# A change to a kernel

A Trainium2 kernel in Tile. Each change is traced through the code before it is run; then its result is given, and at the end why.

## The inputs

From the reference program:

~~~python
D_MODEL = 2048
BATCH = 1
SEQ = 512
DEPTH = 1
DEC_BATCH = 1
DEC_SEQ = 64
PAST_LEN = 512
CHUNK = 64
N_HEADS = 8
HEAD_DIM = 128
ATTN_W = N_HEADS * HEAD_DIM
CONV_GROUPS = 8
CONV_CH = D_MODEL - ATTN_W
CONV_WIDTH = 3
IN_COLS = 3 * ATTN_W + 3 * CONV_CH
D_FF = ((8 * D_MODEL + 3 * 256 - 1) // (3 * 256)) * 256
QBLOCK = 128
EPS = 1e-6
kernel_name = "stick_breaking_shortconv_hybrid_stream_step"
_drawn_inputs = setup_inputs
def setup_inputs(seed: int = 0) -> dict:
    key = jax.random.key(seed)
    ks = jax.random.split(key, 20)
    f32 = jnp.float32
    nrm = lambda k, shape, s: jax.random.normal(k, shape, f32) * s
    return {
        "x_prompt": nrm(ks[0], (BATCH, SEQ, D_MODEL), 1.0),
        "x_sample": nrm(ks[1], (DEC_BATCH, DEC_SEQ, D_MODEL), 1.0),
        "cache_k": nrm(ks[2], (DEPTH, DEC_BATCH, PAST_LEN, N_HEADS, HEAD_DIM), 1.0),
        "cache_v": nrm(ks[3], (DEPTH, DEC_BATCH, PAST_LEN, N_HEADS, HEAD_DIM), 1.0),
        "state_conv": nrm(ks[4], (DEPTH, DEC_BATCH, CONV_WIDTH - 1, CONV_CH), 1.0),
        "g_norm1": 1.0 + nrm(ks[5], (DEPTH, D_MODEL), 0.01),
        "w_in": nrm(ks[6], (DEPTH, D_MODEL, IN_COLS), D_MODEL ** -0.5),
        "g_q": 1.0 + nrm(ks[7], (DEPTH, HEAD_DIM), 0.01),
        "g_k": 1.0 + nrm(ks[8], (DEPTH, HEAD_DIM), 0.01),
        "conv_w": nrm(ks[9], (DEPTH, CONV_WIDTH, CONV_CH), CONV_WIDTH ** -0.5),
        "g_attn_out": 1.0 + nrm(ks[10], (DEPTH, ATTN_W), 0.01),
        "g_conv_out": 1.0 + nrm(ks[11], (DEPTH, CONV_CH), 0.01),
        "w_out": nrm(ks[12], (DEPTH, D_MODEL, D_MODEL), D_MODEL ** -0.5),
        "g_norm2": 1.0 + nrm(ks[13], (DEPTH, D_MODEL), 0.01),
        "w_gate": nrm(ks[14], (DEPTH, D_MODEL, D_FF), D_MODEL ** -0.5),
        "w_up": nrm(ks[15], (DEPTH, D_MODEL, D_FF), D_MODEL ** -0.5),
        "w_down": nrm(ks[16], (DEPTH, D_FF, D_MODEL), D_FF ** -0.5),
    }
def setup_inputs(seed=0):
    import zlib
    import numpy as np
    out = dict(_drawn_inputs(seed))
    spreads = {}
    factors = {'g_norm1': 3.739,
     'g_q': 8.0,
     'g_k': 5.404,
     'g_attn_out': 47.129,
     'g_conv_out': 43.536,
     'g_norm2': 31.593,
     'state_conv': 3.977}
    for name, (base, spread) in spreads.items():
        noise = np.random.default_rng([zlib.crc32(name.encode()), seed]).standard_normal(out[name].shape)
        drawn = base * np.exp(spread * noise) if base else spread * noise
        out[name] = __import__('jax').numpy.asarray(drawn.astype(out[name].dtype))
    for name, factor in factors.items():
        out[name] = (out[name] * factor).astype(out[name].dtype)
    return out
~~~

## The kernel

This version passes the check below. Parts that the changes do not touch are left out, as marked.

~~~python
import heapq
import math
from contextlib import ExitStack
import concourse.bass as bass
import concourse.tile as tile
from concourse import mybir
from concourse.masks import make_identity
from concourse._compat import with_exitstack
F32 = mybir.dt.float32
F32R = mybir.dt.float32r
AF = mybir.ActivationFunctionType
ALU = mybir.AluOpType
PSUM = bass.MemoryType.PSUM
P = 128
TP = 512
TS = 64
T = TP + TS
HALF = T // 2
# ... lines 19 to 23 left out
NG = 8
# ... lines 25 to 33 left out
DC = D // 256
SLOTS = 7
FORMS = 7
STD = 2
# ... lines 38 to 44 left out
def down_calls():
    done, calls, gone = [0] * DC, [], 0
    for d, a, b in DOWN:
        assert done[d] == a and b <= gone + SLOTS
        done[d] = b
        calls.append([p + SLOTS for p in range(gone, min(done)) if p + SLOTS < NFP])
        gone = min(done)
# ... lines 52 to 80 left out
):
# ... lines 82 to 93 left out
    tmp = ctx.enter_context(tc.tile_pool(name="tmp", bufs=2, side="left"))
# ... lines 95 to 98 left out
    acon = tc.alloc_tile_pool(name="acon", bufs=1, side="left")
# ... lines 100 to 138 left out
    def weight_parts(raw, hi, lo, a, b, lo_eng):
        nc.scalar.copy(out=hi[:, a:b], in_=raw[:, a:b])
# ... lines 141 to 175 left out
    def split(hi, lo, src, lo_eng=None):
        nc.scalar.copy(out=hi, in_=src)
        (lo_eng or nc.vector).tensor_tensor(out=lo, in0=src, in1=hi.bitcast(F32), op=ALU.subtract)
    def parts(name):
        t = tmp.tile([P, 2, HALF], F32R, tag="hl", name=name)
# ... lines 181 to 201 left out
    nc.vector.tensor_scalar(out=mneg, in0=m01, scalar1=-NEG, scalar2=NEG, op0=ALU.mult, op1=ALU.add)
# ... lines 203 to 207 left out
    nc.vector.tensor_scalar(out=sneg, in0=s01, scalar1=-NEG, scalar2=NEG, op0=ALU.mult, op1=ALU.add)
    ps_z = tc.alloc_tile_pool(name="ps_z", bufs=1, space=PSUM)
    def misc(name):
        return ps_z.tile([P, 512], F32, tag="misc", name=name, bufs=2)
# ... lines 212 to 224 left out
    def turn_vectors():
        ps = misc("ps_vec")
# ... lines 227 to 262 left out
    def turn_samples(c):
        k0, k1 = SCH[c]
        pss = misc(f"psx_s{c}")
# ... lines 266 to 268 left out
    def turn_x(kt, c, k, sc, pss):
# ... lines 270 to 274 left out
        elif kt < KD - 1:
            st = hpool.tile([P, T], F32, tag="st", name=f"st{kt}", bufs=7)
        else:
            st = rpool.tile([P, T], F32, tag="R", name=f"st{kt}", bufs=2)
        nc.scalar.copy(out=st[:, :TP], in_=psx)
        ks_ = kt - SCH[sc][0]
        nc.scalar.copy(out=st[:, TP:], in_=pss[:, ks_ * TS : (ks_ + 1) * TS])
        stores.append((kt, st))
        st = st.rearrange("p (i t) -> p i t", i=2)
# ... lines 284 to 291 left out
    def square(c, i):
        src = xin[c][:, i, :] if i < 4 else xsn[c]
        r = src.shape[0]
        acc = ssx[:r, i, c : c + 1]
        if i < 4 and c >= len(XCH) - 2:
            nc.vector.scalar_tensor_tensor(out=src, in0=src, scalar=1.0, in1=src, op0=ALU.mult, op1=ALU.mult,
                                           accum_out=acc)
        else:
            nc.scalar.activation(out=src, in_=src, func=AF.Square, accum_out=acc)
    LAG = 3
    stores = []
    with tc.manual_schedule(engines={mybir.EngineType.Activation, mybir.EngineType.DVE, mybir.EngineType.SP}):
# ... lines 304 to 327 left out
        for kt in range(KD + LAG):
# ... lines 329 to 338 left out
            if kt == 0:
                psg = misc("ps_g1")
# ... lines 341 to 347 left out
            if kt == 14:
                nc.scalar.copy(out=hi1[:, :1024], in_=raws[1][:, :1024])
# ... lines 350 to 365 left out
        nc.vector.tensor_scalar(out=ssr, in0=ssr, scalar1=1.0 / D, scalar2=EPS, op0=ALU.mult, op1=ALU.add)
        rst = rpool.tile([P, 5], F32, name="rst")
        nc.gpsimd.tensor_tensor(out=rst, in0=ssr, in1=nhalf, op=ALU.pow)
    def row_scale():
        psr = misc("ps_r1")
        psr2 = misc("ps_r1s")
# ... lines 372 to 378 left out
    def rsqrt_mean(dst, src, n, width, ms=None, t=None):
        if ms is None:
            ms = tmp.tile([P, HALF], F32, tag="ms", name="ms", bufs=1)[:, :width]
            t = tmp.tile([P, HALF], F32, tag="t", name="t", bufs=1)[:, :width]
        y = tmp.tile([P, HALF], F32, tag="y", name="y")[:, :width]
        nc.vector.tensor_scalar(out=ms, in0=src, scalar1=1.0 / n, scalar2=EPS, op0=ALU.mult, op1=ALU.add)
        nc.scalar.activation(out=y, in_=ms, func=AF.Ln)
        nc.scalar.activation(out=y, in_=y, func=AF.Exp, scale=-0.5)
        nc.vector.tensor_tensor(out=t, in0=y, in1=y, op=ALU.mult)
        nc.vector.scalar_tensor_tensor(out=t, in0=t, scalar=-0.5, in1=ms, op0=ALU.mult, op1=ALU.mult)
        nc.vector.scalar_tensor_tensor(out=dst, in0=t, scalar=1.5, in1=y, op0=ALU.add, op1=ALU.mult)
    def channel_sums(src_hi, src_lo, a, b, name):
        ps = misc(name)[:, : b - a]
# ... lines 392 to 421 left out
    def add_squares(acc, src, first):
        if first:
            nc.scalar.activation(out=acc, in_=src, func=AF.Square)
        else:
            sq = tmp.tile([P, HALF], F32, tag="sq", name="sqm")
            nc.scalar.activation(out=sq, in_=src, func=AF.Square)
            nc.gpsimd.tensor_tensor(out=acc, in0=acc, in1=sq, op=ALU.add)
    turns = {}
    def put_mix(g, i, src, gcol, acc, first):
        turns["mx"] = turns.get("mx", 0) + 1
        if "mx" in bt and turns["mx"] % 3 == 0:
            t = bt["mx"]
        else:
            t = tmp.tile([P, 2, HALF], F32R, tag="hl", name="mx")
        nc.scalar.activation(out=t[:, 0], in_=src, func=AF.Copy, scale=gcol)
        add_squares(acc, src, first)
# ... lines 438 to 475 left out
    def group_scale(acc, dst, rows_of):
        four = cpool.tile([P, 2, 2, HALF], F32R, tag="uc", name="sqg")
        for i, (a, b) in enumerate(HALVES):
            sh, sl = four[:, i, 0], four[:, i, 1]
            split(sh, sl, acc[:, a:b])
            yield rows_of
            ss = channel_sums(sh, sl, a, b, "ssg")
            ms, t = (tmp.tile([P, HALF], F32, tag=tag, name=tag + "g") for tag in ("r", "sq"))
            rsqrt_mean(dst[:, a:b], ss, 8 * P, HALF, ms, t)
# ... lines 485 to 517 left out
    def norm_evac(name, gcol, dst_f, dst_hi, dst_lo, first, after=None):
        E = t1.tile([P, T], F32, tag="E", name=f"E{name}", bufs=2)
        def rest(a, b, sh, sl):
# ... lines 521 to 524 left out
            r = tmp.tile([P, HALF], F32, tag="r", name="r")
# ... lines 526 to 532 left out
        def evac(ps, a, b):
            nc.vector.tensor_tensor(out=E[:, a:b], in0=ps, in1=R1[:, a:b], op=ALU.mult)
            sq = tmp.tile([P, HALF], F32, tag="sq", name="sq")
            sh, sl = parts("sq")
            nc.scalar.activation(out=sq, in_=E[:, a:b], func=AF.Square)
            split(sh, sl, sq)
            pipe.spawn(rest(a, b, sh, sl))
        return evac
    def to_tokens(src, name, dst):
        pa = misc(f"{name}a")
# ... lines 543 to 546 left out
        pb = misc(f"{name}b")
        nc.tensor.transpose(pb[:, :P], src[:, T - P : T], ident)
        nc.scalar.copy(out=dst[:, 4, :], in_=pb[:, :P])
    def softplus(dst, ps, scratch):
# ... lines 551 to 553 left out
        nc.vector.scalar_tensor_tensor(out=dst, in0=ps, scalar=0.0, in1=scratch, op0=ALU.max, op1=ALU.add)
    kw = dict(start=False, skip_group_check=True)
    def attend(h, st):
# ... lines 557 to 573 left out
        for b in (2, 1, 0):
# ... lines 575 to 582 left out
            if b == 2:
                nc.gpsimd.tensor_tensor(out=pb[2][:, P:], in0=pb[2][:, P:], in1=pb[3], op=ALU.add)
# ... lines 585 to 587 left out
            if b == 1:
                nc.gpsimd.tensor_tensor(out=pb[1][:, P:], in0=pb[1][:, P:], in1=pb[2], op=ALU.add)
# ... lines 590 to 592 left out
        zs = misc("zs")
# ... lines 594 to 597 left out
        nc.scalar.copy(out=zc, in_=zs[:, TS : TS + 320])
# ... lines 599 to 603 left out
        def weights(b):
            for i in ((2, 3) if b == 2 else (b,)):
                nc.vector.scalar_tensor_tensor(out=zb[i][:, :P], in0=zb[i][:, :P], scalar=0.0, in1=mneg,
                                               op0=ALU.min, op1=ALU.add)
# ... lines 608 to 629 left out
        po = misc("po")
# ... lines 631 to 635 left out
        nc.scalar.copy(out=o_attn[h][:, :TP], in_=po)
# ... lines 637 to 643 left out
        for b in (2, 1, 0):
            nc.gpsimd.tensor_tensor(out=sums[:, b * TS : (b + 1) * TS], in0=sums[:, (b + 1) * TS : (b + 2) * TS],
                                    in1=sp[:, (b + 1) * TS : (b + 2) * TS], op=ALU.add)
        split(sh, sl, sp)
        yield 18
        cz = misc("cz")
# ... lines 650 to 655 left out
        nc.vector.tensor_tensor(out=ws[:, TS:], in0=cz[:, :320], in1=zc, op=ALU.add)
        nc.vector.scalar_tensor_tensor(out=ws[:, 320:], in0=ws[:, 320:], scalar=0.0, in1=sneg,
                                       op0=ALU.min, op1=ALU.add)
        nc.scalar.activation(out=ws[:, TS:], in_=ws[:, TS:], func=AF.Exp)
        yield 16
        os_ = misc("os")
# ... lines 662 to 664 left out
        nc.scalar.copy(out=o_attn[h][:, TP:], in_=os_[:, TS:P])
# ... lines 666 to 677 left out
        st.update(vtok=vtok, vh=vh, vl=vl)
    def keys_cached(st, lag):
        yield lag
        kc = misc("kc")
# ... lines 682 to 684 left out
        nc.scalar.copy(out=st["kcT"], in_=kc)
    def head(h):
        st = {}
# ... lines 688 to 721 left out
    def open_b():
        pipe.flush()
        t1.release()
        bt["pool"] = bpool = tc.alloc_tile_pool(name="bpool", bufs=1, reuse_waits="tile", side="left")
# ... lines 726 to 728 left out
        bt["acc"] = acon.tile([P, T], F32, tag="ac", name="acc_c")
# ... lines 730 to 745 left out
            nc.gpsimd.tensor_copy(u[:, TP + 2 + r : TP + 3 + r], col("st", r * NG + g))
# ... lines 747 to 751 left out
    def end_u(g):
# ... lines 753 to 756 left out
        for r in (1, 2):
            nc.vector.scalar_tensor_tensor(out=c, in0=u[:, r : UW - 2 + r], scalar=col("cw", r * NG + g), in1=c,
                                           op0=ALU.mult, op1=ALU.add)
    def put_o(g, i, t):
# ... lines 761 to 765 left out
        put_mix(g, i, t, col("gc", g), bt["acc"][:, a:b], g == 0)
    def conv_group(g):
        gates = []
        def evac_gc(ps, a, b):
            t = tmp.tile([P, HALF], F32, tag="sq", name="gcr")
# ... lines 771 to 777 left out
        def evac_gb(ps, a, b):
# ... lines 779 to 782 left out
            t = tmp.tile([P, HALF], F32, tag="y", name="gbr")
# ... lines 784 to 789 left out
    CU = [x for g in range(STD, NG, 2) for x in (("u", g), ("u", g + 1), ("b", g))]
    NCU = len(CU)
    CU += [("o", d) for d in range(DC)]
    cstart = [3 * AW + CW, 3 * AW + 2 * CW, 3 * AW, 3 * AW + P]
    cfree, cregion, cst, coper = [], {}, {}, {}
    cwanted = [(n, c) for n in range(NCU) for c in range(2)] + [(n, None) for n in range(NCU, len(CU))]
    cturn = [0]
    def call_columns(gone):
        cfree.extend(gone)
        while cwanted:
# ... lines 800 to 807 left out
            if c is None:
                d = CU[n][1]
# ... lines 810 to 814 left out
            else:
                c0 = cstart[c + 2 * (CU[n][0] == "b")] + CU[n][1] * P
# ... lines 817 to 820 left out
    def conv_prepare(n, p_):
        st, tt, m = cst.setdefault(n, {"left": 7, "gone": []}), nc.vector.tensor_tensor, NP if n < NCU else NH // 2
        gone, early = st["gone"], n < NCU
# ... lines 824 to 827 left out
        at = st["at"]
        if first_sum or not early and p_ == 6:
# ... lines 830 to 833 left out
            if not early:
                tt(out=own, in0=a21, in1=a22, op=ALU.add)
            tt(out=a21, in0=a21, in1=a11, op=ALU.subtract)
            if not early:
                tt(out=a11, in0=own, in1=a11, op=ALU.subtract)
            elif p_ == 6:
                tt(out=own, in0=a21, in1=a22, op=ALU.add)
        if not early and p_ == 3:
            tt(out=at[3], in0=at[3], in1=at[6], op=ALU.subtract)
        src = at[p_]
        cturn[0] += 1
        whl = wpool.tile([P, 2, NP, P], F32R, tag=("whi", "wlo")[cturn[0] % 2], name="whl")[:, :, :m]
        coper[n, p_] = whl
        nc.scalar.copy(out=whl[:, 0], in_=src)
        if first_sum and p_ == 7:
            tt(out=at[6], in0=at[7], in1=at[4], op=ALU.add)
        tt(out=whl[:, 1], in0=src, in1=whl[:, 0].bitcast(F32), op=ALU.subtract)
        gone.append(p_)
        if early and p_ in (6, 7) and not first_sum:
            tt(out=at[5], in0=at[6], in1=st["a11"], op=ALU.add)
            tt(out=at[3], in0=st["a12"], in1=at[6], op=ALU.subtract)
        if p_ == 4 or (p_ in (2, 6, 7) and all(q in gone for q in (2, 6, 7)) if early else p_ == 3):
            c = int(p_ == 4)
            q = cregion.pop((n, c))[0]
            if n < NCU or (n, 1 - c) not in cregion:
                call_columns([q])
    ft = {}
    def conv_frames(n, p_, j):
        if n >= NCU:
            t = ft[p_][:, j]
            return t[:, 0, :], t[:, 1, :]
        if p_ in (5, 6, 7, 4):
            q = {5: 0, 6: 1, 7: 2, 4: 3}[p_]
            t = bt[q][:, j] if q else xt[j][:, 0, 1]
            return t[:, 0, :], t[:, 1, :]
        return x_two(2 * j + (p_ > 1), int(p_ == 3))
    def conv_multiply(ps, n, p_, start):
        whl, m = coper.pop((n, p_)), NP if n < NCU else NH // 2
        for j in range(m):
            xh, xl = conv_frames(n, p_, j)
            for q, (w_, x_) in enumerate(((0, xh), (1, xh), (0, xl))):
                mm(ps, whl[:, w_, j, :], x_, start=(start and j == 0 and q == 0), stop=(j == m - 1 and q == 2),
                   skip_group_check=True)
            pipe.tick()
    def conv_run(n, p_):
        st, (kind, g) = cst[n], CU[n]
        def kept(tag):
            t = tmp.tile([P, HALF], F32, tag=tag, name="part", bufs=None if tag == "r" else 1)
            nc.scalar.copy(out=t, in_=st["y"])
            return t
        def done(c, i, ps, part=None):
            a, b = HALVES[i]
            tag = {(0, 0): "sq", (1, 1): "y"}.get((c, i), "r") if kind == "u" else "y"
            if kind == "o":
                x = x2(2 * g + c)[:, a:b]
                if part is None:
                    nc.scalar.copy(out=x, in_=ps)
                else:
                    nc.vector.tensor_tensor(out=x, in0=ps, in1=part, op=ALU.add)
                return
            t = st[c, i] = tmp.tile([P, HALF], F32, tag=tag, name="cv")
            if part is not None:
                nc.vector.tensor_tensor(out=t, in0=ps, in1=part, op=ALU.add)
                ps = t
            nc.vector.tensor_tensor(out=t, in0=ps, in1=R1[:, a:b], op=ALU.mult)
            if kind == "b":
                put_o(g + c, i, t)
            elif (1 - c, i) in st:
                if i:
                    begin_u(g)
                put_u(a, b, st[0, i], st[1, i])
        if p_ == 1:
            st["y"] = ps_pj.tile([P, HALF], F32, tag="pj", name="psy")
            conv_multiply(st["y"], n, 1, True)
            st["p1"] = kept("r" if n == NCU else "ms")
        elif p_ == 2:
            x = (misc("psx3") if n == NCU else ps_z.tile([P, 512], F32, tag="z0", name="psx2"))[:, :HALF]
            conv_multiply(x, n, 2, True)
            done(0, 0, x, st["p1"])
        elif p_ == 6:
            conv_multiply(st["y"], n, 6, False)
            st["u2"] = kept("r" if n == NCU + 1 else "t")
# ... lines 916 to 927 stand in the diff
            if kind == "u":
                end_u(g)
        st["left"] -= 1
        if not st["left"]:
            del cst[n]
    def load_forms(tile_, at, f):
        ft[f] = tile_[:, at : at + NH // 2]
        nc.sync.dma_start(out=ft[f].bitcast(F32), in_=form_dram[f - 1].rearrange("j f p t -> p j f t"))
    def open_out():
        xpool.release()
        bt["y"] = ypool = tc.alloc_tile_pool(name="ypool", bufs=1, reuse_waits="tile", side="right")
        x2t.extend(ypool.tile([P, 2, T], F32, tag=f"y{j}", name=f"x2_{j}") for j in range(NP))
        bt["m"] = tc.alloc_tile_pool(name="mpool", bufs=1, reuse_waits="tile", side="right")
        bt["mc"] = bt["m"].tile([P, 2, NG, 2, HALF], F32R, name="mixc")
        bt["R"] = rpool.tile([P, T], F32, tag="R", name="R_c", bufs=2)
        pipe.spawn(load_rest())
        pipe.spawn(state_out())
        pipe.spawn(group_scale(bt["acc"], bt["R"], 7), 7 * 28)
    def load_rest():
        for i in range(2):
            yield 80
            nc.sync.dma_start(out=bt["mc"][:, i].bitcast(F32), in_=mix_dram[i].rearrange("k f p t -> p k f t"))
    def add_x(d):
        nc.gpsimd.dma_start(out=x2t[d], in_=xt_dram[2 * d : 2 * d + 2].rearrange("k p t -> p k t"), accum_op=ALU.add)
    def state_out():
        yield 6
        pst = misc("ps_state")
        nc.tensor.transpose(pst[:32, :P], cstate.rearrange("p a r g -> p (a r g)"), ident)
        cst = rpool.tile([32, P], F32, name="cst")
        nc.scalar.copy(out=cst, in_=pst[:32, :P])
        nc.sync.dma_start(out=conv_prompt[0, 0].rearrange("r (g c) -> (r g) c", c=P), in_=cst[:16, :])
        nc.sync.dma_start(out=conv_sample[0, 0].rearrange("r (g c) -> (r g) c", c=P), in_=cst[16:, :])
    x2t = []
    def x2(kt):
        return x2t[kt // 2][:, kt % 2, :]
    for g in range(STD):
        conv_group(g)
    for j in range(NP):
        nc.sync.dma_start(out=xt[j][:, 0, 1].bitcast(F32), in_=xs_dram[0, j].rearrange("f p t -> p f t"))
    pipe.flush()
# ... lines 968 to 974 stand in the diff
            corder += [(n, 5), (n + 1, 5), (n, 4), (n, 3), (n + 1, 4), (n + 1, 3)]
        elif n == NCU + 1:
            pass
        elif n == NCU + 2:
# ... lines 979 to 985 stand in the diff
    begin = [(), (3, 4), (5,), (6, 7), (8,), (), (9,), (10, 11), (12,)]
    turn_mode = ExitStack()
    for k_, (n, p_) in enumerate(corder):
        if (n, p_) == (NCU - 1, 1):
            turn_mode.enter_context(tc.manual_schedule(engines={mybir.EngineType.SP}))
        if k_ == len(begin) - 1:
            start_mode.close()
        conv_run(n, p_)
        for q in begin[k_] if k_ < len(begin) else range(k_ + 4, min(k_ + 5, len(corder))):
            conv_prepare(*corder[q])
        if n == NCU - 1 and p_ in (6, 7, 4):
            q = {6: 1, 7: 2, 4: 3}[p_]
            t = bt["pool"].tile([P, NH, 2, HALF], F32R, tag=f"t{q}", name=f"forms{q}")
            for at, f in enumerate({1: (1, 2), 2: (6, 7), 3: (5, 3)}[q]):
                load_forms(t, 4 * at, f)
            if p_ == 7:
# ... lines 1002 to 1008 stand in the diff
        if k_ == len(corder) - 4:
            split_weight(nc.vector)
    turn_mode.close()
    ypool, mpool, mc, R_c = (bt[n] for n in ("y", "m", "mc", "R"))
    def out_proj(two, R, after=None):
        for c in range(D // 256):
            whi, wlo = next_weight()
            for j in range(2):
                kt = 2 * c + j
                for i, (a, b) in enumerate(HALVES):
                    ps = ps_pj.tile([P, HALF], F32, tag="pj", name="pjo")
                    product(ps, whi, wlo, slice(j * P, (j + 1) * P), two, 8, i)
                    t = tmp.tile([P, HALF], F32, tag="r", name="po")
                    nc.vector.tensor_tensor(out=t, in0=ps, in1=R[:, a:b], op=ALU.mult)
                    nc.vector.tensor_tensor(out=x2(kt)[:, a:b], in0=t, in1=x2(kt)[:, a:b], op=ALU.add)
                if after:
                    after(kt)
    pipe.flush()
    bt["pool"].release()
    cpool.release()
    apool.release()
    acon.release()
    h2pool = tc.alloc_tile_pool(name="h2pool", bufs=1, reuse_waits="tile", side="left")
    SB = 2 * FORMS
    h2s = [h2pool.tile([P, n * SB, HALF], F32R, tag=f"s{n}", name=f"h2_s{n}") for n in (2, 1)]
    h2z = h2pool.tile([P, 3 * KD - 3 * SB, HALF], F32R, tag="z", name="h2_z")
    places = [h2s[0][:, q, :] for q in range(2 * SB)] + [h2z[:, q, :] for q in range(6)]
    places += [h2s[1][:, q, :] for q in range(SB)]
    h2a = [(places[2 * k], places[2 * k + 1]) for k in range(KD)]
    b22s = [(places[2 * k], places[2 * k + 1]) for k in range(KD, KD + NP)]
    b12pool = tc.alloc_tile_pool(name="b12pool", bufs=1, reuse_waits="tile", side="left")
    b12h = b12pool.tile([P, NP, HALF], F32R, name="b12h")
    b12l = b12pool.tile([P, NP, HALF], F32R, name="b12l")
    acc2t = b12pool.tile([P, 2, HALF], F32, tag="acc2", name="acc2")
    acc2 = [acc2t[:, i, :] for i in range(2)]
    def h2(kt, i):
        if i == 0:
            return h2a[kt]
        return b22s[kt // 2] if kt % 2 else (b12h[:, kt // 2, :], b12l[:, kt // 2, :])
    def after_b2(kt):
        for i, (a, b) in enumerate(HALVES):
            hi, lo = h2(kt, i)
            src = x2(kt)[:, a:b]
            nc.scalar.activation(out=hi, in_=src, func=AF.Copy, scale=col("g2", kt))
            nc.vector.scalar_tensor_tensor(out=lo, in0=src, scalar=col("g2", kt), in1=hi.bitcast(F32),
                                           op0=ALU.mult, op1=ALU.subtract)
            if kt == 0:
                nc.scalar.activation(out=acc2[i], in_=src, func=AF.Square)
            else:
                sq = tmp.tile([P, HALF], F32, tag="sq", name="sq2")
                nc.scalar.activation(out=sq, in_=src, func=AF.Square)
                nc.gpsimd.tensor_tensor(out=acc2[i], in0=acc2[i], in1=sq, op=ALU.add)
        if kt % 4 == 3:
            m = kt // 4
            for k in (4 * m, 4 * m + 2):
                nc.sync.dma_start(out=x2_dram[k : k + 2].rearrange("k p t -> p k t"), in_=x2t[k // 2])
    out_proj(lambda k, i: (mc[:, i, k, 0, :], mc[:, i, k, 1, :]), R_c, after_b2)
    R2 = rpool.tile([P, T], F32, tag="R", name="R2", bufs=2)
    parts2 = []
    for i in range(2):
        sh, sl = parts("sq2")
        split(sh, sl, acc2[i])
        parts2.append((sh, sl))
    def row_scale2():
        for i, (a, b) in enumerate(HALVES):
            ss = channel_sums(*parts2[i], a, b, "ss2")
            rsqrt_mean(R2[:, a:b], ss, D, HALF)
    mpool.release()
    tpool = tc.alloc_tile_pool(name="tpool", bufs=1, reuse_waits="tile", side="right")
    t12 = tpool.tile([P, 2, NP - 1, 2, HALF], F32R, name="t12")
    t12z = tpool.tile([P, 2, 2, HALF], F32R, tag="t12z", name="t12z")
    t34 = []
    def frame_sum(p_, j, f):
        q = {5: 0, 6: 1, 7: 0, 4: 1}[p_]
        return t34[j][:, q, f, :] if p_ in (7, 4) else t12[:, q, j, f, :] if j < NP - 1 else t12z[:, q, f, :]
    turn = [0]
    def ps_tile(name):
        turn[0] += 1
        if turn[0] % 2:
            return ps_pj.tile([P, HALF], F32, tag="pj", name=name)
        return ps_z.tile([P, 512], F32, tag=f"z{turn[0] // 2 % 3}", name=name)[:, :HALF]
    def frame_sums():
        for j in range(NP):
            ev, od = x2(2 * j), x2(2 * j + 1)
            ge, go = col("g2", 2 * j), col("g2", 2 * j + 1)
            b11 = tmp.tile([P, HALF], F32, tag="ms", name="b11", bufs=1)
            b22 = tmp.tile([P, HALF], F32, tag="t", name="b22", bufs=1)
# ... lines 1096 to 1112 left out
    stage0 = [lambda: tmp.tile([P, 2, HALF], F32R, tag="hl", name="form"),
              lambda: rpool.tile([P, 2, HALF], F32R, tag="R", name="form_R", bufs=2),
              lambda: tmp.tile([P, 2, HALF], F32R, tag="hl", name="form"),
              lambda: b12pool.tile([P, 2, HALF], F32R, tag="acc2", name="form_b")]
    def put_form(fp, n, src):
        if fp == NFP - 1 and n > 3:
            t = spare.pop(0)()
        elif fp == 0 and stage0:
            t = stage0.pop(0)()
        else:
            t = tmp.tile([P, 2, HALF], F32R, tag="hl", name="form")
# ... lines 1124 to 1146 left out
            del hid[fp]
        if fp == NFP - 1 and (c, i) in ((0, 1), (1, 0)):
            if i:
                pipe.spawn(last_forms())
            return
        if (c, i) != (0, 1):
            put_form(fp, {(0, 0): 1, (1, 0): 2, (1, 1): 3}[c, i], h[c, i])
        if "t1" not in h and (0, 0) in h and (0, 1) in h:
            h["t1"] = h[0, 0]
            both(h[0, 1], h[0, 0], h["t1"])
            put_form(fp, 5, h["t1"])
        if "t2" not in h and "t1" in h and (1, 1) in h:
            both(h[0, 1], h[1, 1], h[0, 1])
            put_form(fp, 7, h[0, 1])
            h["t2"] = h[1, 1]
            both(h[1, 1], h["t1"], h["t2"])
            put_form(fp, 6, h["t2"])
        if "t2" in h and (1, 0) in h:
            both(h[1, 0], h["t2"], h[1, 0])
            put_form(fp, 4, h[1, 0])
            del hid[fp]
    def finish(kind, fp, c, i, ps, part=None):
        a, b = HALVES[i]
        if kind == "gate":
            s = gates[c, i] = tmp.tile([P, HALF], F32, tag="r" if i else "y", name="gs")
        else:
            s = tmp.tile([P, HALF], F32, tag="sq", name="ut") if c == i else h2pool.tile([P, HALF], F32, tag="hx", name="ux", bufs=2)
        if part is None:
            nc.vector.tensor_tensor(out=s, in0=ps, in1=R2[:, a:b], op=ALU.mult)
        else:
            nc.vector.tensor_tensor(out=s, in0=ps, in1=part, op=ALU.add)
            nc.vector.tensor_tensor(out=s, in0=s, in1=R2[:, a:b], op=ALU.mult)
        if kind == "gate":
            nc.scalar.activation(out=s, in_=s, func=AF.Silu)
            return
        nc.vector.tensor_tensor(out=s, in0=s, in1=gates.pop((c, i)), op=ALU.mult)
        hid.setdefault(fp, {})[c, i] = s
        put_forms(fp, c, i)
    def wide(kind, hold=None):
        pss = {}
        for kk in range(2):
            whi, wlo = next_weight()
            for i, j in ((1, 0), (1, 1), (0, 0), (0, 1)):
                if kk == 0:
                    pss[j, i] = ps_tile("pw")
                for k in range(8):
                    xh, xl = h2(8 * kk + k, i)
                    for n, (w_, x_) in enumerate(((whi, xh), (wlo, xh), (whi, xl))):
                        mm(pss[j, i], w_[:, k, j * P : (j + 1) * P], x_,
                           start=(kk == 0 and k == 0 and n == 0), stop=(kk == 1 and k == 7 and n == 2))
                    pipe.tick()
                if kk == 1:
                    finish(kind, 0, j, i, pss[j, i])
            if hold and kk == 0:
                hold()
    region = {}
    free = []
    wanted = [(0, 0), (1, 0), (0, 1), (1, 1)] + [(n, c) for n in range(2, NGU) for c in range(2)]
    wanted += [(n, None) for n in range(NGU, len(UNITS))]
    def room(n, c):
        if c is not None:
            return [h for h in free if h == ("AB"[c], n % 2)]
        if UNITS[n][3] <= 4:
            lone = [h for h in free if (h[0], 1 - h[1]) not in free]
            return (lone or free)[-1:]
        both = [[(t, 0), (t, 1)] for t in "AB" if (t, 0) in free and (t, 1) in free]
        return both[0] if both else []
    hold = []
    def load_columns(gone=(), one=False):
        free.extend(gone)
        while wanted and room(*wanted[0]) and (one or not hold):
            n, c = wanted.pop(0)
            one = False
            kind, i, a, m = UNITS[n]
            w = {"gate": w_gate, "up": w_up, "down": w_down}[kind]
            halves = room(n, c)
            for h in halves:
                free.remove(h)
            t = raw_tile[halves[0][0]]
            t = t[:, halves[0][1], :] if len(halves) == 1 else t.rearrange("p h e -> p (h e)")
# ... lines 1227 to 1233 stand in the diff
                region[n, 0], region[n, 1] = (v[:, :, :, 0, :], halves), (v[:, :, :, 1, :], ())
            else:
                region[n, c] = t.rearrange("p (j s c) -> p j s c", s=2, c=P), halves
    pipe.spawn(frame_sums(), 20)
    wide("gate", row_scale2)
    load_columns([("A", 0)])
    wide("up", lambda: load_columns([("A", 1)]))
    pipe.flush()
    b12pool.release()
    w2pool = tc.alloc_tile_pool(name="w2pool", bufs=1, reuse_waits="tile", side="left")
    raw_tile["B"] = w2pool.tile([P, 2, 2048], F32, name="raw_b")
    load_columns([("B", 0), ("B", 1)])
    slots = {}
    def frames(n, p_):
        kind, _, a, m = UNITS[n]
        if kind == "down":
            return [(slots[a + j][p_ - 1][:, 0, :], slots[a + j][p_ - 1][:, 1, :]) for j in range(m)]
        if p_ < 3:
            return h2a[p_ - 1 :: 2]
        if p_ == 3:
            return b22s
        return [(frame_sum(p_, j, 0), frame_sum(p_, j, 1)) for j in range(m)]
    NU = len(UNITS)
    order = [(0, 1), (0, 2), (1, 1), (1, 2), (0, 6), (0, 7), (0, 5), (0, 3), (0, 4), (1, 6), (1, 7), (1, 5)]
    for n in range(1, NU):
        if n == NGU - 2:
            order += [(n + 1, 1), (n + 1, 2), (n, 3), (n + 1, 6), (n + 1, 7), (n + 1, 5), (n, 4)]
            continue
        if n == NGU - 1:
            order += [(n, 3), (n, 4), (n + 1, 1), (n + 1, 2), (n + 1, 6), (n + 1, 7), (n + 1, 5)]
            continue
        if n + 1 < NU:
            order.append((n + 1, 1))
        order += [(n, 3), (n, 4)] if n + 1 < NU else [(n, 4), (n, 3)]
        if n + 1 < NU:
            order += [(n + 1, p_) for p_ in (2, 6, 7, 5)]
    unit = {}
    operand = {}
    slot_turn = [0]
    def weight_sums(n):
        st, m, tt = unit[n], UNITS[n][3], nc.vector.tensor_tensor
        st["a21"], st["a22"] = (region[n, 1][0][:, :, q, :] for q in range(2))
        st["s1"] = w2pool.tile([P, NP, P], F32, tag="s1", name="s1")[:, :m]
        tt(out=st["s1"], in0=st["a21"], in1=st["a22"], op=ALU.add)
        yield
        tt(out=st["a21"], in0=st["a21"], in1=st["a11"], op=ALU.subtract)
        yield
        tt(out=st["a11"], in0=st["s1"], in1=st["a11"], op=ALU.subtract)
        yield 6
        tt(out=st["a12"], in0=st["a12"], in1=st["a11"], op=ALU.subtract)
        yield 3
    summing = []
    def prepare(n, p_):
        st = unit.setdefault(n, {"summed": -1})
        m = UNITS[n][3]
        if p_ == 1:
            st["a11"], st["a12"] = (region[n, 0][0][:, :, q, :] for q in range(2))
        if p_ == 6:
            while st["summed"] != 6:
                one_sum(n)
        if p_ == 3:
            while st["summed"] != 3:
                one_sum(n)
        src = {1: "a11", 2: "a12", 3: "a12", 4: "a22", 5: "s1", 6: "a11", 7: "a21"}[p_]
        slot_turn[0] += 1
        whl = wpool.tile([P, 2, NP, P], F32R, tag=("whi", "wlo")[slot_turn[0] % 2], name="whl")[:, :, :m]
        split(whl[:, 0], whl[:, 1], st[src])
        operand[n, p_] = whl
        if n >= NGU:
            if p_ == 1:
                summing.append(n)
            if summing and p_ != 2:
                k = summing[0]
                if unit[k]["summed"] != 6 or p_ == 6:
                    one_sum(k)
                if unit[k]["summed"] == 3:
                    summing.pop(0)
        if p_ in (3, 4):
            st["gone"] = st.get("gone", 0) + 1
            if n < NGU:
                load_columns(region.pop((n, p_ - 3))[1])
            elif st["gone"] == 2:
                load_columns(region.pop((n, 0))[1])
    def one_sum(n):
        st = unit[n]
# ... lines 1319 to 1328 left out
    def run(n, p_):
        st = unit[n]
        kind, fp = UNITS[n][:2]
        def kept(tag):
            t = tmp.tile([P, HALF], F32, tag=tag, name="part", bufs=1)
            nc.scalar.copy(out=t, in_=st["y"])
            return t
        def done(c, i, ps, part=None):
            if kind != "down":
                finish(kind, fp, c, i, ps, part)
            elif n in last:
                store_y(n, c, i)
        def add(c, i, ps, part=None):
            if kind != "down":
                return
            if n in first:
                if part is not None:
                    nc.vector.tensor_tensor(out=acc[fp, c, i], in0=ps, in1=part, op=ALU.add)
                else:
                    nc.scalar.copy(out=acc[fp, c, i], in_=ps)
                return
            if ps is not None:
                nc.vector.tensor_tensor(out=acc[fp, c, i], in0=ps, in1=acc[fp, c, i], op=ALU.add)
            if part is not None:
                nc.gpsimd.tensor_tensor(out=acc[fp, c, i], in0=acc[fp, c, i], in1=part, op=ALU.add)
# ... lines 1354 to 1356 left out
        if p_ == 1:
            st["y"] = ps_pj.tile([P, HALF], F32, tag="pj", name="psy")
            multiply(st["y"], n, 1, True)
            st["p1"] = kept("ms")
        elif p_ == 2:
            x = ps_z.tile([P, 512], F32, tag="z0", name="psx2")[:, :HALF]
            multiply(x, n, 2, True)
            add(0, 0, x, st["p1"])
            done(0, 0, x, st["p1"])
        elif p_ == 6:
            multiply(st["y"], n, 6, False)
            st["u2"] = kept("ms" if n == NGU - 1 else "t")
            if later:
                add(1, 0, None, st["u2"])
        elif p_ == 7:
            st["w"] = ps_z.tile([P, 512], F32, tag=f"z{n % 2 + 1}", name="psw")[:, :HALF]
            multiply(st["w"], n, 7, True)
            if later:
                add(1, 1, st["w"])
        elif p_ == 5:
            multiply(st["y"], n, 5, False)
            u4 = kept("acc")
            add(1, 1, None if later else st["w"], u4)
            done(1, 1, st["w"], u4)
        elif p_ == 3:
            multiply(st["y"], n, 3, False)
            add(0, 1, st["y"])
            done(0, 1, st["y"])
        else:
            multiply(st["w"], n, 4, False)
            add(1, 0, st["w"], None if later else st["u2"])
            done(1, 0, st["w"], st["u2"])
# ... lines 1389 to 1394 left out
    acc = {}
    both, one = {}, {}
    down = {}
    def take_blocks(d):
# ... lines 1399 to 1403 left out
        elif d < 3:
            t = down["t"] if d == 1 else ypool.tile([P, 4, HALF], F32, tag=f"y{NP - 1}", name=f"acc{d}")
            two = [t[:, 0:2, :], t[:, 2:4, :]]
        elif d < 6:
            four = [pool.tile([P, HALF], F32, tag=tag, name=f"acc{d}", bufs=2)
                    for pool, tag in (((tmp, "y"), (tmp, "r")) if d == 4 else ((tmp, "sq"), (h2pool, "hx")))
                    for _ in range(2)]
            for q, ap in enumerate(four):
                acc[d, q // 2, q % 2] = ap
            return
        else:
            pool, tag = (tmp, "hl") if d == 6 else (rpool, "R")
            two = [pool.tile([P, 2, HALF], F32, tag=tag, name=f"acc{d}", bufs=2) for _ in range(2)]
        for c, t in enumerate(two):
            both[d, c] = t
            for i in range(2):
                acc[d, c, i] = t[:, i, :]
# ... lines 1421 to 1429 left out
    def add_residual(d):
        for c in range(2):
            for i, (a, b) in enumerate(HALVES):
                nc.gpsimd.dma_start(out=acc[d, c, i], in_=x2_dram[2 * d + c][:, a:b], accum_op=ALU.add)
# ... lines 1434 to 1445 left out
        slots[p] = [t[:, 2 * f : 2 * f + 2, :] for f in range(FORMS)]
        nc.sync.dma_start(out=t.bitcast(F32), in_=hid_dram[p].rearrange("f p t -> p f t"))
    def store_y(n, c, i):
        d = UNITS[n][1]
        src, cs, f0 = acc[d, c, i], slice((2 * d + c) * P, (2 * d + c + 1) * P), HALVES[i][0]
# ... lines 1451 to 1463 left out
        elif (d, c) in one:
            rest = both[d, c].rearrange("p i t -> p (i t)")[:, 2 * P : 2 * P + 2 * r], 2 * P
        one[d, c] = i
        def work():
            yield 4 if quick else 9
            po = misc("pot")[:, : 3 * P]
# ... lines 1470 to 1476 left out
            nc.scalar.copy(out=ob, in_=po[:, : 2 * P].rearrange("p (i c) -> p i c", c=P))
            if rest:
                obs = down["pool"].tile([2 * r, P], F32, tag="obs", name="obs", bufs=4)
                nc.scalar.copy(out=obs[:nr], in_=po[:nr, 2 * P :])
# ... lines 1481 to 1497 left out
    for k_, (n, p_) in enumerate(order):
# ... lines 1499 to 1506 left out
        for p in turned.get((n, p_), ()):
# ... lines 1508 to 1522 left out
        if p_ == 2:
            for d in residual.get(n, ()):
# ... lines 1525 to 1558 left out
~~~

## The check

Each version is built for the chip and then run in the instruction-level simulator with its race detector on. The run must end, and the outputs must be finite and agree with the reference within bounds. A version can fail by a data race, a semaphore race, a deadlock, NaN or inf, wrong values, a read of memory that it has not written, or a refusal by the build. The simulator fills memory that was never written with NaN and refuses most reads of bytes that still belong to an earlier tile. Tile gives a tile its slot at its first write; tiles of one tag take their slots in the order in which the code first writes them, while other ready work may be reordered; a deadlock over slots is found when the kernel is built. The race detector takes semaphore waits and drains, with what follows from them, as order. Queue order serves between TensorE's matmuls and transposes, except in the row-tile case below; on another engine it does not order a compute instruction's write after an earlier compute instruction's read, whatever the distance. It also counts as data races, when nothing orders them, two engines on one PSUM bank and 32-partition quadrant, reads included; two matmuls from different row tiles of one tiling mode into one bank and quadrant; and two Pool instructions in which different Q7 cores both read or both write the same 16 partitions, the cores being counted from each operand's start partition. A wait on an engine's compute instruction covers its earlier compute instructions. Most reads of SBUF or PSUM bytes last written under another tensor's name are refused, padding included.

## Change 1, to the kernel above

~~~diff
--- before.py
+++ after.py
@@ -916,12 +916,20 @@
         elif p_ == 7:
             st["w"] = ps_z.tile([P, 512], F32, tag=f"z{n % 2 + 1}", name="psw")[:, :HALF]
             conv_multiply(st["w"], n, 7, True)
+        elif p_ == 5 and n == 0:
+            x = misc("psx5")[:, :HALF]
+            conv_multiply(x, n, 5, True)
+            st["p5"] = tmp.tile([P, HALF], F32, tag="acc", name="part5", bufs=1)
+            nc.scalar.copy(out=st["p5"], in_=x)
+            u4 = tmp.tile([P, HALF], F32, tag="ms", name="part", bufs=1)
+            nc.gpsimd.tensor_tensor(out=u4, in0=st["p5"], in1=st["u2"], op=ALU.add)
+            done(1, 1, st["w"], u4)
         elif p_ == 5:
             conv_multiply(st["y"], n, 5, False)
             done(1, 1, st["w"], kept("acc"))
         elif p_ == 3:
             conv_multiply(st["y"], n, 3, False)
-            done(0, 1, st["y"])
+            done(0, 1, st["y"], st.get("p5"))
         else:
             conv_multiply(st["w"], n, 4, False)
             done(1, 0, st["w"], st["u2"])
@@ -968,7 +976,7 @@
     open_units()
     corder = [(0, 1), (0, 2), (1, 1), (1, 2), (0, 7), (0, 6), (0, 5), (0, 3), (0, 4), (1, 6), (1, 7), (1, 5)]
     for n in range(2, len(CU)):
-        if n == NCU - 1:
+        if n in (NCU - 1, len(CU) - 1):
             corder += [(n, 1), (n - 1, 3), (n - 1, 4), (n, 6), (n, 7), (n, 5), (n, 2), (n, 4), (n, 3)]
         elif n == NCU:
             corder += [(n + q, p_) for a in ((1, 2), (6, 7)) for q in range(2) for p_ in a]
@@ -979,7 +987,6 @@
             corder += [(n, p_) for p_ in (1, 2, 6, 7, 5)]
         else:
             corder += [(n, 1), (n - 1, 3), (n - 1, 4), (n, 2), (n, 6), (n, 7), (n, 5)]
-    corder += [(len(CU) - 1, 3), (len(CU) - 1, 4)]
     start_mode = ExitStack()
     start_mode.enter_context(tc.manual_schedule(engines={mybir.EngineType.Activation, mybir.EngineType.DVE}))
     conv_prepare(1, 1)
@@ -1002,7 +1009,7 @@
                 load_forms(apool.tile([P, NH // 2, 2, HALF], F32R, tag="oa", name="forms0"), 0, 4)
         if (n, p_) == (NCU - 1, 3):
             open_out()
-        if n >= NCU and p_ == (3 if n < NCU + 2 else 4):
+        if n >= NCU and p_ == (3 if n < NCU + 2 or n == len(CU) - 1 else 4):
             add_x(n - NCU)
         if k_ in (len(corder) - 10, len(corder) - 5):
             load_weight()
@@ -1227,7 +1234,8 @@
             wide_ = P if c is not None else 2 * P
             c0 = 2 * i * P + (c or 0) * P
             t = t[:, : 2 * m * wide_]
-            nc.sync.dma_start(out=t.rearrange("p (k e) -> p k e", e=wide_),
+            (nc.scalar if n < 2 and c == 1 else nc.sync).dma_start(
+                              out=t.rearrange("p (k e) -> p k e", e=wide_),
                               in_=w[2 * a * P : 2 * (a + m) * P, c0 : c0 + wide_].rearrange("(k p) c -> p k c", p=P))
             if c is None:
                 v = t.rearrange("p (j s h c) -> p j s h c", s=2, h=2, c=P)
~~~

### Trace

**Step 1. The diff in order.**
- Hunk 1a: for `n == 0`, product 5 goes to a `misc` PSUM tile, is copied to an `acc` tile of `tmp`, and is added to `u2` on Pool into an `ms` tile.
- Hunk 1b: product 3 passes `st.get("p5")` as `part`.
- Hunk 2: `n == len(CU) - 1` takes the order 1, (n-1: 3, 4), 6, 7, 5, 2, 4, 3. The trailing `corder +=` for products 3 and 4 is removed.
- Hunk 3: `add_x` for the last unit moves from product 4 to product 3.
- Hunk 4: the loads with `n < 2 and c == 1` go out on the Activation queue.

**Step 2. Does the algebra of unit 0 still hold?** `CU` has 3 × 3 = 9 entries before the eight `o` units, so `NCU` = 9, `len(CU)` = 17, and unit 0 is `("u", 2)`. Write p1..p7 for the products.
- Before: `y` = p1, then p1+p6 (kept as `u2`), then p1+p6+p5, then +p3. Block (1,1) = p7 + (p1+p6+p5), block (0,1) = p1+p6+p5+p3, and (1,0) = p7+p4+u2.
- After: `x` = p5 alone, with `start` true at j = 0, q = 0. `u4` = p5 + u2 = p1+p6+p5, so (1,1) is unchanged. `y` stays p1+p6, product 3 makes it p1+p6+p3, and `done(0, 1, st["y"], st.get("p5"))` adds p5.

In `done` with kind `u`, the part branch adds into `t`, sets `ps = t`, and multiplies by `R1`. The scale covers the whole sum. Other units get None from `st.get`, so their (0,1) is as before. The values agree up to fp32 rounding.

**Step 3. Is `u2` written before Pool reads it?** The order begins (0,1) (0,2) (1,1) (1,2) (0,7) (0,6) (0,5) (0,3) (0,4). Trip 5 writes `u2` in tag `t`; trip 6 reads it, and trip 8 reads it again. The next writer of `t` is (1,6) at trip 9. Both Pool inputs and its output are SBUF F32 tiles of 128 partitions starting at 0. Pool never sees `x`, since `nc.scalar.copy(out=st["p5"], in_=x)` brings it out of PSUM first. The operands are legal.

**Step 4. Could the one-slot tags deadlock?** Tag `ms`, in order of first write: p1 of unit 0 (trip 0, read at trip 1), p1 of unit 1 (trip 2, read at trip 3), `u4` (trip 6, read in the same trip), then p1 of unit 2 (trip 12). Each reader stands before the next writer. Tag `acc`: `part5` at trip 6, read at trips 6 and 7; the next is `kept("acc")` at (1,5), trip 11.

Activation and DVE are in manual order through this point, because `start_mode` closes at `k_` = 8. Activation issues the copy, Pool adds, and DVE waits for `u4` in `done(1, 1, ...)`. Nothing the copy or Pool needs stands later in DVE's list. The chain runs one way and closes.

**Step 5. PSUM for `psx5`.** `misc` is `[P, 512]` F32 with `bufs=2`: one 2 KiB bank per tile, and `[:, :HALF]` is 288 columns. It is a bank apart from `y` (`pj`) and `w` (`z1` for n = 0). By the Trainium skill's page on PSUM, a starting matmul clears the written-bits of its whole bank and quadrants; with a separate bank, the open group in `y` keeps its bits, so product 3 still accumulates.

Could a pipe task inside `conv_multiply` take both `misc` slots while `x` is open? `pipe.flush()` stands before this loop, and the printed spawns of `open_out` come at (8,3). The body of `put_u` is left out, but its first call for these units is at trip 7, after `x` has been read. No printed task competes.

**Step 6. Trip count and completeness of the new tail.** Old last nine: (16,1) (15,3) (15,4) (16,2) (16,6) (16,7) (16,5) (16,3) (16,4). New: (16,1) (15,3) (15,4) (16,6) (16,7) (16,5) (16,2) (16,4) (16,3). Both have nine entries, with all seven products of unit 16 and the last two of unit 15, so `left` reaches 0. The length is equal, so the alternation of `whi`/`wlo` through `cturn` and the trips `len(corder) - 10`, `- 5` and `- 4` are unmoved.

**Step 7. Do the in-place weight sums tolerate p6 before p2?** For an `o` unit, preparing 6 forms `own` = a21+a22, a21 -= a11, a11 = own - a11. Product 1 is prepared earlier, so the old a11 is already used. Product 2 reads a12, which those printed lines do not write. Product 3 does `tt(out=at[3], in0=at[3], in1=at[6], op=ALU.subtract)`, which spoils a12 if it shares storage with `at[2]`; 2 still comes before 3. Products 7 and 5 follow 6 as before, and 4 reads a22, not written. Lines 824 to 827 and 830 to 833 are left out, among them the views in `at`; the printed ones show no conflict.

Region bookkeeping: product 4 pops (16,1) with (16,0) still present, and product 3 then pops (16,0) and calls `call_columns`. Units 9 and 10 already use 4 then 3, and after unit 16 no columns are wanted. The index `[0]` exists on both entries, since either can be popped.

**Step 8. Does a weight load overwrite unit 16's columns early?** At trip len-10 the prepared entries reach len-6, which is (16,6); (15,3) and (15,4) were prepared by trip len-11, so unit 15's columns are finished. At len-5 the last entry, (16,3), is prepared before `load_weight()` in the same trip. Which buffer `load_weight` takes is left out, but the points at which each unit's columns finish are the same as in the old order.

**Step 9. Unit 16's accumulators.** p1 sits in `ms` from (16,1) to (16,2), six trips later. `group_scale` wakes after 196 ticks, 49 products of four, so around (15,4), and calls `rsqrt_mean` with `ms` and `t` given from tags `r` and `sq`; it does not take `ms`. `u2` in `t` comes after unit 15's use at (15,4). `w` is `z1`, `x` is `z0`, `y` is a `pj` tile: distinct. Sums: (1,1) = p7+p1+p6+p5, (0,0) = p2+p1, (1,0) = p7+p4+u2, (0,1) = p1+p6+p5+p3. All four blocks are right.

**Step 10. `add_x`.** With unit 16 the condition now fires at product 3, the last. All four writes of `x2t[7]` precede the accumulating DMA in the code, so the copy in `done(0, 1, ...)` cannot replace the added residual. Had the test stayed at 4, that would have been lost; `n == len(CU) - 1` closes it.

**Step 11. The Activation-queue loads.** `wanted` begins (0,0) (1,0) (0,1) (1,1). The last two need B halves, which arrive with `load_columns([("B", 0), ("B", 1)])`; only these two move. They are F32 to F32 with no accumulate and no transpose. The Trainium skill's DMA page gives Activation as a hardware-descriptor issuer next to SP, so the transfer is legal. It also says nothing orders DMAs by queue; the later SP load into ("B", 0) for unit 2 is ordered by Tile's dependency on the same tile.

`raw_b` lies where `b12pool` was; its first write must wait for `b12h` and `b12l` to be released. Their last readers come from `wide("up", ...)`, earlier in the code, and the printed manual modes are closed by then. An Activation wait on earlier work makes no cycle.

**Step 12. Weighing.** No printed line gives a fault. The riskiest new access is product 3's use of `p5` in the one-slot tag `acc`, closed by the next `acc` writer standing at (1,5), four trips later. What remains open is the left-out preparation lines for an `o` unit with 6 ahead of 2. The forecast is that this version passes.

Verdict before the run: it passes the check (chance of passing: 87 in 100).

### Result

The version passed the check.

## Why change 1 passed

A near version deadlocked:

~~~text
DeadlockException: Deadlock detected!
Tile part5_6360 (needed by I-6361, InstTensorCopy from kernel.py::923) is waiting for a slot of tag 'sq' of pool 'tmp' (bufs=2); all of that tag's slots are held by cv_6202, cv_6271.
If the tiles on a line above must be live at the same time, raise bufs= for their tag or give some of them another tag.
  line 1563, in kernel: with _tile.TileContext(nc) as tc:
~~~

From that version to this one:

~~~diff
--- before.py
+++ after.py
@@ -920,7 +920,7 @@
             x = misc("psx5")[:, :HALF]
             conv_multiply(x, n, 5, True)
-            st["p5"] = tmp.tile([P, HALF], F32, tag="sq", name="part5")
+            st["p5"] = tmp.tile([P, HALF], F32, tag="acc", name="part5", bufs=1)
             nc.scalar.copy(out=st["p5"], in_=x)
-            u4 = tmp.tile([P, HALF], F32, tag="acc", name="part", bufs=1)
+            u4 = tmp.tile([P, HALF], F32, tag="ms", name="part", bufs=1)
             nc.gpsimd.tensor_tensor(out=u4, in0=st["p5"], in1=st["u2"], op=ALU.add)
             done(1, 1, st["w"], u4)
~~~

The change could most easily break over slots of `tmp`. At trip 6, `part5` is written in (0,5) and must live until (0,3) at trip 7 reads it.

In the near version it had tag `sq`, which the message gives as `bufs=2`. In `done`, a `u` block takes `sq` only at (c, i) = (0, 0), so the holders `cv_6202` and `cv_6271` are the (0,0) blocks of units 0 and 1, from trips 1 and 3. `put_u` frees unit 0's only once (1,0) exists, at (0,4), trip 8. That work cannot come first: product 4 adds into `st["w"]`, which `done(1, 1, st["w"], u4)` must read before it, and `u4` needs `part5`. The message decides this, with the code's order.

`tag="acc", name="part5", bufs=1` avoids it: no printed `acc` tile is written before `part5`, so its slot is free at trip 6, and the next printed `acc` writer is `kept("acc")` at (1,5), trip 11. `u4` had to leave `acc`, since it is needed at trip 6 while `part5` lives to trip 7 (sharing that one slot: not run). In `ms`, unit 1's p1 was read at trip 3 and unit 2's p1 comes at trip 12.

On a chip. No chip run of this version is shown, and a pass in the simulator leaves that open.

The trace in hindsight. The forecast was right. Step 4 decided it: it lists every printed writer and reader of `acc` and `ms` around trip 6, and its trips recount correctly. It does not say that `sq` was full there, but the passing version does not use `sq` for `part5`. Steps 7 and 8 rested on left-out lines (the views in `at`, and which buffer `load_weight` takes). Step 9 took 196 as a delay in ticks, and step 11 took `raw_b` to lie where `b12pool` was; both are inferred. The pass settles in the simulator the open doubt about preparing 6 before 2.

To carry over. When a change keeps a new partial result in a shared tag under manual order, list who holds each slot at its first write and check that their last readers stand earlier in that order.
